# A change to a kernel

A Trainium2 kernel in raw Bass. Each change is traced through the code before it is run; then its result is given, and at the end why.

## The inputs

From the reference program:

~~~python
D_MODEL = 1024
BATCH = 1
SEQ = 256
DEPTH = 2
N_HEADS = 8
HEAD_DIM = 64
QK_WIDTH = 2 * N_HEADS * HEAD_DIM
V_WIDTH = N_HEADS * 2 * HEAD_DIM
Q_BLOCK = 128
ATTN_SCALE = HEAD_DIM ** -0.5
CONV_WIDTH = 31
D_FF = 3584
N_EXPERTS = 8
TOP_K = 2
PLE_DIM = 256
N_EVEN = (DEPTH + 1) // 2
N_ODD = DEPTH // 2
NORM_EPS = 1e-6
LN_EPS = 1e-5
kernel_name = 'hybrid_diffattn_conformer_moe_ple'
~~~

The reference program's inputs, by name, type and shape:

~~~text
x: float32 [1, 256, 1024]
p: float32 [2, 1, 256, 256]
mix_norm_g: float32 [2, 1024]
ffn_norm_g: float32 [2, 1024]
attn_w_qkv: float32 [1, 1024, 3072]
attn_w_o: float32 [1, 1024, 1024]
attn_g_q: float32 [1, 2, 64]
attn_g_k: float32 [1, 2, 64]
attn_lam_q1: float32 [1, 64]
attn_lam_k1: float32 [1, 64]
attn_lam_q2: float32 [1, 64]
attn_lam_k2: float32 [1, 64]
attn_g_sub: float32 [1, 128]
conv_w_pw1: float32 [1, 1024, 2048]
conv_b_pw1: float32 [1, 2048]
conv_w_dw: float32 [1, 31, 1024]
conv_b_dw: float32 [1, 1024]
conv_ln_g: float32 [1, 1024]
conv_ln_b: float32 [1, 1024]
conv_w_pw2: float32 [1, 1024, 1024]
conv_b_pw2: float32 [1, 1024]
ffn_w_gate: float32 [1, 1024, 3584]
ffn_w_up: float32 [1, 1024, 3584]
ffn_w_down: float32 [1, 3584, 1024]
moe_w_router: float32 [1, 1024, 8]
moe_b_router: float32 [1, 8]
moe_w_gate: float32 [1, 8, 1024, 3584]
moe_w_up: float32 [1, 8, 1024, 3584]
moe_w_down: float32 [1, 8, 3584, 1024]
ple_w_proj: float32 [2, 256, 1024]
ple_norm_g: float32 [2, 1024]
ple_gate_norm_g: float32 [2, 1024]
ple_w_gate: float32 [2, 1024, 1024]
~~~

## The kernel

This version passes the check below. Parts that the changes do not touch are left out, as marked.

~~~python
from contextlib import ExitStack
import concourse.bass as bass
from concourse import mybir
F32 = mybir.dt.float32
F32R = mybir.dt.float32r
I32 = mybir.dt.int32
ACT = mybir.ActivationFunctionType
ALU = mybir.AluOpType
AX = mybir.AxisListType.X
P = 128
CW = 512
UNIT = 2 * CW
# ... lines 13 to 15 left out
CG = 32
RING = 14
SPLIT = 4
def program(nc, x, p, mix_norm_g, ffn_norm_g, attn_w_qkv, attn_w_o, attn_g_q, attn_g_k,
# ... lines 20 to 24 left out
    _, S, D = x.shape
    T = S // P
    KT = D // P
    FF = ffn_w_gate.shape[2]
    STEPS = FF // CW
# ... lines 30 to 32 left out
    TAPS = conv_w_dw.shape[1]
    NQKV = attn_w_qkv.shape[2] // CW
    NO = D // CW
    LIGHT = P // 2
# ... lines 37 to 39 left out
    EXTRA = P // 4
# ... lines 41 to 52 left out
    U_FFN = U_WO + 4 * NO
    JOB = 3 * STEPS * 4
    U_PROJ0 = U_FFN + JOB - 4
# ... lines 56 to 64 stand in the diff
    wpw1, wpw2 = conv_w_pw1[0], conv_w_pw2[0]
    with ExitStack() as ctx:
        def sb(name, shape, dt=F32, to=ctx):
# ... lines 68 to 74 stand in the diff
        ident = sb("identity", [P, P])
        iota = sb("iota", [P, P])
        ones = sb("ones", [P, P])
        vecs = sb("column_vectors", [P, 96])
        small = sb("small", [P, 160])
        rbias = sb("router_bias", [P, NE])
# ... lines 81 to 89 stand in the diff
            ("lambda_vectors", [P, 4, HD], F32), ("stacked_identity", [P, CG], F32))
# ... lines 91 to 97 stand in the diff
        ahi, alo = overlay(("act_hi", [P, KT, S], F32R), ("act_lo", [P, KT, S], F32R))
        prob, amix, amixT, ident_r, mask_r = overlay(("prob", [P, 3, 2, 3 * P], F32), ("mixed_prob", [P, 2, 3 * P], F32),
# ... lines 100 to 106 left out
        sg, hid, hThi, hTlo, ysb, sel, selg, selT = overlay(
            ("silu_gate", [P, T, CW], F32), ("hidden", [P, T, CW], F32),
            ("hidden_T_hi", [P, T, CW], F32R), ("hidden_T_lo", [P, T, CW], F32R),
            ("expert_out", [P, D], F32), ("one_hot", [P, T, P], F32),
            ("one_hot_gated", [P, T, P], F32), ("one_hot_gated_T", [P, S], F32))
        _, hTf, _, selgl, _, hidl, sell = overlay(
            ("before_hidden_T", [P, 2 * T * CW], F32), ("hidden_T", [P, 4, P], F32),
# ... lines 114 to 120 stand in the diff
        sg_row, hid_row, hThi_row, hTlo_row = row_of(sg), row_of(hid), row_of(hThi), row_of(hTlo)
        cT, cy, csq = overlay(("conv_in_T", [P, KT, TAPS + S], F32), ("conv_out_T", [P, KT, S], F32),
                              ("conv_square", [P, KT, S], F32))
        emb, _, sgm, gbc, pThi, pTlo = overlay(
            ("embedding", [P, T, D], F32), ("beside_hidden_T", [P, D], F32), ("gate_sigmoid", [P, T, CW], F32),
# ... lines 126 to 135 stand in the diff
        def w4(b):
            at = W4_AT + b % 4 * TAPG * P
            return shared[:, at:at + TAPG * P].rearrange("p (k n) -> p k n", k=TAPG)
        ps = ctx.enter_context(nc.psum_tensor("psum", [P, 8, CW], F32))
# ... lines 140 to 154 left out
        piece_in = [sem(f"piece_in{i}") for i in range(RING)]
        hi_done = sem("hi_done")
        lo_done = sem("lo_done")
        unit_used = sem("unit_used")
# ... lines 159 to 164 left out
        g_in = sem("g_in")
# ... lines 166 to 176 left out
        x_half = sem("x_half")
# ... lines 178 to 184 left out
        alo_done = sem("alo_done")
# ... lines 186 to 208 left out
        pT_ready = sem("pT_ready")
        pThi_done = sem("pThi_done")
        pTlo_done = sem("pTlo_done")
        e_sq = sem("e_sq")
        e_std = sem("e_std")
        e_done = sem("e_done")
# ... lines 215 to 238 left out
        hf_done = sem("h_rows_done")
        sel_done = sem("one_hot_done")
        rows_ready = sem("gathered_rows_ready")
# ... lines 242 to 267 left out
        y_done = sem("y_done")
        sc_ready = sem("scatter_ready")
        sc_done = sem("scatter_added")
        scl_ready = sem("extra_scatter_ready")
        scl_done = sem("extra_scatter_added")
# ... lines 273 to 278 stand in the diff
            if s == 3:
                return slice(f * P, (f + 1) * P)
            at = f // 2 * 2 * P
            return slice(at + f % 2, at + 2 * P, 2)
        def after(n, per, j):
            return n if j is None else j * per + n
# ... lines 285 to 292 left out
        BGATE = [0, 16, 48, 64]
        BUP = [8, 24, 56, 68]
        BDOWN = [32, 40, 72, 80]
        HALF = BGATE[2]
# ... lines 297 to 300 left out
            def to(self, n):
                while self.next < n:
                    self.one(self.next, self.j)
                    self.next += 1
# ... lines 305 to 315 left out
        def raw(u):
            return ring[:, (u // 2) % RING, (u % 2) * UNIT:(u % 2 + 1) * UNIT]
# ... lines 318 to 325 left out
        def _(sp):
            def load(piece, src, j, kt=4):
                slot = piece % RING
                if piece >= RING:
                    sp.wait_ge(lo_done, after(2 * (piece - RING) + 2, JOB, j))
                dst = ring[:, slot, :].rearrange("p (t n) -> p t n", t=kt)
                sp.dma_start(dst, src).then_inc(piece_in[slot], 16)
# ... lines 333 to 336 left out
            def feed_forward(first, wg, wu, wd, j=None, proj=None):
                def rows(at, s):
# ... lines 339 to 369 left out
            def rows(at, wd, s, j):
# ... lines 371 to 374 left out
            def expert(first, wg, wu, wd, j=None):
                for s in range(3):
                    wide(first + GATE[s] // 2, wg, s, j)
                    if s:
                        rows(first + DOWN[s - 1] // 2, wd, s - 1, j)
                    wide(first + UP[s] // 2, wu, s, j)
                columns(first + GATE[3] // 2, wg, STEPS - 1, j)
                columns(first + UP[3] // 2, wu, STEPS - 1, j)
                rows(first + DOWN[2] // 2, wd, 2, j)
                rows(first + DOWN[3] // 2, wd, 3, j)
            def big_half(h, wg, wu, wd):
                first, j = U_MOE // 2, 1 + h
# ... lines 387 to 403 left out
            sp.wait_ge(consts_in, 16 * N_CONSTS)
# ... lines 405 to 408 left out
            feed_forward(U_FFN // 2, ffn_w_gate[0], ffn_w_up[0], ffn_w_down[0],
                         proj=ple_w_proj[0])
            for c in range(NO):
                columns((U_GATE0 + 4 * c) // 2, ple_w_gate[0], c)
            for i, c in enumerate((0, 2, 1, 3)):
# ... lines 414 to 419 stand in the diff
            def weights_of(column):
                e = sp.snap(sp.value_load(jtab[0:1, column], min_val=0, max_val=NE - 1))
                return [w[0, bass.ds(e, 1), :, :].rearrange("a k n -> (a k) n")
                        for w in (moe_w_gate, moe_w_up, moe_w_down)]
            big = weights_of(slice(1, 2))
            big_half(0, *big)
            expert((U_MOE + HALF) // 2, *weights_of(slice(2, 3)), 1)
# ... lines 427 to 434 stand in the diff
                for t in range(T):
                    sp.wait_ge(out_ready, T * c + t + 1)
                    sp.dma_start(out[0, t * P:(t + 1) * P, c * CW:(c + 1) * CW],
                                 xres[:, t, c * CW:(c + 1) * CW]).then_inc(stored, 16)
            sp.wait_ge(stored, 16 * NO * T)
        @block.gpsimd
        def _(pool):
# ... lines 442 to 453 left out
            for i, src in enumerate((attn_lam_q1, attn_lam_k1, attn_lam_q2, attn_lam_k2)):
                pool.dma_start(lamv[:, i, :], src.broadcast_to([P, HD])).then_inc(late_in, 16)
            pool.dma_start(wr[:, :, :], moe_w_router[0].rearrange("(t p) e -> p t e", p=P)).then_inc(late_in, 16)
            pool.dma_start(rbias[:, :], moe_b_router.broadcast_to([P, NE])).then_inc(late_in, 16)
# ... lines 458 to 474 stand in the diff
                pe.wait_ge(lo_done, after(u + 1, JOB, j))
            def three(dst, ahi_, alo_, bhi_, blo_, first, last, **kw):
                pe.matmul(dst, ahi_, bhi_, start=first, stop=False, **kw)
                pe.matmul(dst, ahi_, blo_, start=False, stop=False, **kw)
                return pe.matmul(dst, alo_, bhi_, start=False, stop=last, **kw)
            def linear_unit(u, i, banks, tiles, j=None, ah=ahi, al=alo):
                wait_unit(u, j)
                s = u % SPLIT
                for k in range(2):
                    kt = 2 * i + k
                    cols = slice(k * CW, (k + 1) * CW)
                    for t in range(tiles):
                        rows = slice(t * P, (t + 1) * P)
# ... lines 488 to 490 left out
            def linear_tiles(first, banks, j):
                for t in range(T):
                    rows = slice(t * P, (t + 1) * P)
# ... lines 494 to 515 left out
            def x_transpose(update, half, banks=4):
                pe.wait_ge(x_half, 2 * (update - 1) + half + 1)
                transpose_half(xres, half, banks)
            def linear(u0, c0, chunks, stage, update=None):
                for c in range(chunks):
                    if c0 + c >= 2:
                        pe.wait_ge(chunk_free, c0 + c - 1)
                    for i in range(4):
# ... lines 524 to 529 stand in the diff
                pe.wait_ge(h_done, after(n, STEPS, i))
# ... lines 531 to 535 left out
            def down(u, n, s, tiles, j, i, side=lambda place: None):
                pe.wait_ge(hTlo_done, after(n, STEPS, i))
# ... lines 538 to 655 left out
            def p_transpose(i, bank):
                pe.wait_ge(p_in, 32 + 16 * i)
                for k in range(2):
                    for t in range(T):
# ... lines 660 to 680 stand in the diff
                    pe.wait_ge(alo_done, 8 + 2)
                    p_transpose(0, 4)
# ... lines 683 to 694 stand in the diff
            def gate(u_gate, stage, j, late, banks=4, last=False):
                for c in range(NO):
                    if last and c == NO - 1:
                        linear_tiles(u_gate + 4 * c, banks + 2 * c, j)
                        break
                    for n in range(4):
                        if c == 0:
                            pe.wait_ge(alo_done, 4 * stage + max(n, 1) + 1)
# ... lines 703 to 736 left out
            for ch in range(KT):
# ... lines 738 to 741 left out
                for k in range(TAPG):
                    for g in range(4):
                        rows = slice(g * CG, (g + 1) * CG)
# ... lines 745 to 750 left out
            for b in range(KT):
                pe.wait_ge(csq_done, b // 2 + 1)
# ... lines 753 to 761 stand in the diff
                        last = pe.matmul(ps[:, 0, 2 * t * NE:2 * (t + 1) * NE], a[:, kt, rows], wr2[:, kt, :],
# ... lines 763 to 768 stand in the diff
            pe.matmul(ps[:, 1, NE:2 * NE], ones[:, :], m[:, 0, :], start=False, stop=True,
# ... lines 770 to 773 left out
            def gather_rows(slots, bank):
                if slots == LIGHT:
                    for t in range(T):
                        for half in range(2):
                            last = pe.matmul(ps[half * LIGHT:(half + 1) * LIGHT, bank, :], sel[:, t, 0:LIGHT],
                                             hrow[:, t, half * CW:(half + 1) * CW], start=t == 0, stop=t == T - 1)
                    last.then_inc(rows_ready, 2)
                else:
                    for half in range(2):
                        for t in range(T):
                            last = pe.matmul(ps[:, bank + half, :], sel[:, t, :], hrow[:, t, half * CW:(half + 1) * CW],
                                             start=t == 0, stop=t == T - 1)
                        last.then_inc(rows_ready, 1)
            def gather_transpose(slots, bank, n, j):
                for half in range(1 if slots == LIGHT else 2):
                    pe.wait_ge(rows_done, after(n + (2 if slots == LIGHT else half + 1), 2, j))
                    for k in range(4):
# ... lines 791 to 800 stand in the diff
                for t in range(T):
                    last = pe.transpose(ps[:, bank, t * P:(t + 1) * P], selg[:, t, :], ident[:, :])
                last.then_inc(selT_ready, 1)
            def next_rows(j, slots, bank=6):
                pe.wait_ge(selT_done, j + 1)
                pe.wait_ge(sel_done, j + 2)
                gather_rows(slots, bank)
# ... lines 808 to 815 stand in the diff
                    return GROUPS + BETWEEN + n if between else after(GROUPS + n, GROUPS, j)
                def wait_raw(u):
                    slot = (u // 2) % RING
                    pe.wait_ge(piece_in[slot],
# ... lines 820 to 834 left out
                def light_linear(unit, s, bank, middle=None):
                    for i in range(UNITS[s]):
# ... lines 837 to 842 left out
                        if s == 0 and unit == GATE[0] and i == 3 and pair is not None:
# ... lines 844 to 848 left out
                            pe.sem_inc(unit_used, JOB)
# ... lines 850 to 854 left out
                def light_down(s):
                    pe.wait_ge(ghThi_done, step(s + 1))
                    per = UNITS[s] // 2
# ... lines 858 to 868 stand in the diff
                    pe.wait_ge(gsilu_done, step(s))
                    if s == 2 and (last_job or between):
                        pe.wait_ge(selT_done, done + 1)
                    light_linear(GATE[s], s, 0, s - 1 if s else None)
                    if s == 0:
                        pe.wait_ge(sc_done, 4 * done + 4)
# ... lines 875 to 880 stand in the diff
                    next_rows(j, P)
                light_down(2)
                light_transpose(3)
                if not (last_job or between):
                    gather_transpose(P, 6, 2, j)
                light_down(3)
                pe.wait_ge(y_done, 2 * done + 2)
# ... lines 888 to 892 left out
            def small_job(j):
# ... lines 894 to 916 left out
                def small_down(s):
                    pe.wait_ge(ghTlo_done, step(s + 1))
                    for kt in range(UNITS[s]):
# ... lines 920 to 922 left out
                        rows = slice(kt * P, (kt + 1) * P)
# ... lines 924 to 941 left out
            def big_half(h):
# ... lines 943 to 1012 left out
                def down_section(s):
                    pe.wait_ge(ghTlo_done, GROUPS + seen + s + 1)
                    def main(kt):
                        rows = slice(kt * P, (kt + 1) * P)
# ... lines 1017 to 1082 left out
            def big_extra_scatter():
                pe.wait_ge(yl_done, 1)
                pe.wait_ge(y_done, 6)
                for half in range(2):
# ... lines 1087 to 1093 stand in the diff
            big_extra_scatter()
            pe.wait_ge(tab_done, 1)
            pairs, last = job_counts(pe)
# ... lines 1097 to 1107 stand in the diff
        @block.scalar
        def _(act):
            def split_hi(u, j):
                act.wait_ge(piece_in[(u // 2) % RING],
                            after(16 * (u // 2 // RING + 1), 16 * (JOB // 2 // RING), j))
                if u >= SPLIT:
                    act.wait_ge(unit_used, after(u - SPLIT + 1, JOB, j))
                act.activation(whi[:, u % SPLIT, :], raw(u), ACT.Copy).then_inc(hi_done, 1)
            split = Splitter(split_hi)
            own = Order(act, act_seq)
            rows = [(V_MIX, mix_norm_g, 16), (V_FFN, ffn_norm_g, 16), (V_PLEG, ple_gate_norm_g, 16),
                    (V_BPW1, conv_b_pw1, 16), (V_BDW, conv_b_dw, 8), (V_LNG, conv_ln_g, 8),
                    (V_LNB, conv_ln_b, 8)]
            for at, src, n in rows:
                act.dma_start(kT[at:at + n, 0, 0:P], src.rearrange("l (c n) -> (l c) n", n=P)
                              ).then_inc(consts_in, 16)
# ... lines 1124 to 1133 stand in the diff
                act.activation(std, ssum, ACT.Sqrt, bias=eps, scale=1.0 / D).then_inc(std_done, 1)
            def hi_half(tp, half, gain, banks=4):
# ... lines 1136 to 1161 left out
            for c in range(NQKV):
                q = U_QKV + 4 * c + 3
                pair = ps[:, 2 * (c % 2):2 * (c % 2) + 2, :]
# ... lines 1165 to 1251 left out
            act.wait_ge(pT_ready, 1)
            act.activation(pThi[:, :, :], ps[:, 4, :].rearrange("p (k n) -> p k n", k=2),
                           ACT.Copy).then_inc(pThi_done, 1)
# ... lines 1255 to 1262 stand in the diff
                                         ACT.Square, accum_out=hsq[:, t:t + 1])
                own.step(ins)
                act.activation(hstd[:, 0:2], hsq[:, 0:2], ACT.Sqrt, bias=eps, scale=1.0 / D).then_inc(e_std, 1)
            def gate_sigmoid(i, c, q, j, banks=4):
# ... lines 1267 to 1269 left out
                for t in range(T):
                    if by_tile and t == 0:
                        act.wait_ge(tile_done, 1)
                    elif by_tile or t == 0:
                        act.wait_ge(unit_used, after(q + 1, JOB, j))
# ... lines 1275 to 1278 left out
            square_half(2, 0)
            hi_half(12, 0, vec(V_PLEG))
            split.to(q + 4)
            square_half(2, 1)
# ... lines 1283 to 1289 stand in the diff
            split.to(q + 4)
            gate_sigmoid(0, 0, q, None)
            split.to(q + 6)
            square_half(3, 0)
# ... lines 1294 to 1329 left out
            for b in range(4):
                act.wait_ge(cent_done, b + 1)
                act.activation(csq[:, 2 * b:2 * b + 2, :], cy[:, 2 * b:2 * b + 2, :],
                               ACT.Square).then_inc(csq_done, 1)
            act.wait_ge(var_ready, 1)
            act.activation(xn[:, 0, CW:CW + S], ps[:, 3, 0:S], ACT.Sqrt, bias=lneps,
                           scale=1.0 / D).then_inc(cstd_done, 1)
            for b in range(KT):
                act.wait_ge(cn_done, b // 2 + 1)
                act.activation(csq[:, b, :], cy[:, b, :], ACT.Silu, bias=vecs[:, V_LNB + b:V_LNB + b + 1],
                               scale=vecs[:, V_LNG + b:V_LNG + b + 1]).then_inc(cs_done, 1)
# ... lines 1341 to 1350 stand in the diff
            act.activation(small[:, 140:142], small[:, 138:140], ACT.Exp).then_inc(r_step, 1)
            def gather_hi(n, j):
                for b in range(2):
                    act.wait_ge(xe_ready, after(n + b + 1, 2, j))
                    act.activation(xehi[:, 4 * b:4 * b + 4, :],
                                   ps[:, 6 + b, :].rearrange("p (k n) -> p k n", k=4),
                                   ACT.Copy).then_inc(xehi_done, 1)
            def rows_copy(slots, bank, n, j):
                if slots == LIGHT:
                    act.wait_ge(rows_ready, after(n + 2, 2, j))
                    act.activation(rows_g[:, 0, :], ps[:, bank, :], ACT.Copy).then_inc(rows_done, 2)
                else:
                    for half in range(2):
                        act.wait_ge(rows_ready, after(n + half + 1, 2, j))
                        act.activation(rows_g[:, half, :], ps[:, bank + half, :], ACT.Copy).then_inc(rows_done, 1)
            def gather_light(n, j, bank=7, last_alone=False):
                act.wait_ge(xe_ready, after(n + 2, 2, j))
# ... lines 1368 to 1379 stand in the diff
                def hidden_T(s):
                    act.wait_ge(ghT_ready, step(s + 1))
                    n = UNITS[s] // 2
                    act.activation(hTf[:, 0:n, :], ps[:, 2, 0:n * P].rearrange("p (f n) -> p f n", f=n),
                                   ACT.Copy).then_inc(ghThi_done, 1)
                act.sem_inc(hi_done, JOB)
                for s in range(GROUPS):
                    if s:
                        hidden_T(s - 1)
                    cols = UNITS[s] * HW // 4
                    act.wait_ge(lo_done, after(first + GATE[s] + UNITS[s], JOB, unit_job))
                    act.wait_ge(gh_done, step(s))
                    act.activation(sg_row[:, 0:cols], ps[:, 0, 0:cols], ACT.Silu).then_inc(gsilu_done, 1)
                    if s == 1:
                        act.wait_ge(selT_ready, done + 1)
                        act.activation(selT[:, :], ps[:, 2 if last_job else 6, 0:S], ACT.Copy).then_inc(selT_done, 1)
                if not (last_job or between):
                    rows_copy(P, 6, 2, j)
# ... lines 1398 to 1403 stand in the diff
                act.wait_ge(lo_done, after(first + JOB, JOB, unit_job))
                act.activation(ysb[:, 0:CW], ps[:, 3, :], ACT.Copy).then_inc(y_done, 2)
                if not last_job:
                    split.to(split.next + 2)
# ... lines 1408 to 1438 left out
            def big_half(h):
# ... lines 1440 to 1483 left out
                rows_copy(LIGHT, 1, 2, 1 + h)
                split.to(U_MOE + BDOWN[two] + 4)
                small_hi(two)
                extra_T(two)
# ... lines 1488 to 1494 stand in the diff
            act.wait_ge(unit_used, U_MOE + 3 * JOB)
            for half in range(2):
                act.activation(ysb[:, half * CW:(half + 1) * CW], ps[:, 4 + half, :],
                               ACT.Copy).then_inc(y_done, 1)
            act.wait_ge(tab_done, 1)
            pairs, last = job_counts(act)
# ... lines 1501 to 1519 stand in the diff
            for c in range(NO):
                split.to(U_END)
                gate_sigmoid(1, c, U_GATE1 + 4 * c + 3, last, 0)
        @block.vector
        def _(dve):
            def split_lo(u, j):
                dve.wait_ge(hi_done, after(u + 1, JOB, j))
                dve.tensor_tensor(wlo[:, u % SPLIT, :], raw(u), whi[:, u % SPLIT, :].bitcast(F32),
# ... lines 1528 to 1536 stand in the diff
                dve.wait_ge(ssq_a, 2 * r)
# ... lines 1538 to 1580 left out
            for c in range(NQKV):
                q = U_QKV + 4 * c + 3
                pair = ps[:, 2 * (c % 2):2 * (c % 2) + 2, :]
# ... lines 1584 to 1676 left out
            def feed_forward(u0, n0, j, job):
# ... lines 1678 to 1703 left out
                dve.wait_ge(unit_used, after(u, JOB, j))
# ... lines 1705 to 1708 left out
            dve.wait_ge(pThi_done, 1)
            dve.tensor_tensor(pTlo[:, :, :], ps[:, 4, :].rearrange("p (k n) -> p k n", k=2),
# ... lines 1711 to 1717 stand in the diff
                    dve.wait_ge(g_in, 32)
                for t in range(T):
                    n = own.add(dve.scalar_tensor_tensor(
                        emb[:, t, :], ps[:, banks + 2 * t:banks + 2 * t + 2, :].rearrange("p b n -> p (b n)"),
# ... lines 1722 to 1728 stand in the diff
                    own.step(dve.tensor_tensor(emb[:, t, cols], emb[:, t, cols], sgm[:, t, :], ALU.mult))
                    if t == T - 1:
                        dve.sem_inc(chunk_free, 1)
                    ins = dve.tensor_tensor(xres[:, t, cols], xres[:, t, cols], emb[:, t, cols], ALU.add)
                    if i:
                        ins.then_inc(out_ready, 1)
                    else:
                        n = own.add(ins)
                if not i:
                    own.wait(n)
                    dve.sem_inc(x_half, 1)
                    dve.wait_ge(x_half, 2 * (r - 1) + c + 1)
# ... lines 1741 to 1813 left out
            for b in range(4):
                pair = cy[:, 2 * b:2 * b + 2, :]
# ... lines 1816 to 1822 left out
            for b in range(4):
                dve.wait_ge(ahi_done, 20 + b + 1)
                dve.tensor_tensor(alo[:, 2 * b:2 * b + 2, :], csq[:, 2 * b:2 * b + 2, :],
                                  ahi[:, 2 * b:2 * b + 2, :].bitcast(F32), ALU.subtract).then_inc(alo_done, 1)
# ... lines 1827 to 1831 left out
            q = U_PW2 + 3
            split.to(q + 4)
            add_half(0, q, 0, 4)
# ... lines 1835 to 1841 stand in the diff
            square_half(4, 1)
            lo_half(6, 1, vec(V_FFN + KT))
            root(4)
            dve.wait_ge(g_in, 16)
            for t in range(T):
                dve.scalar_tensor_tensor(hrow[:, t, :], xres[:, t, :], rstd[:, t:t + 1], ysb[:, :],
                                         ALU.mult, ALU.mult).then_inc(hf_done, 1)
# ... lines 1849 to 1909 left out
            keymax, entries, over, pairs, need = (few[:, i:i + 1] for i in range(5))
# ... lines 1911 to 1974 left out
            for i, (_, dst) in enumerate(rows_of):
                n = own.add(dve.reduce_sum(dst, grid(1 + i), AX))
            own.wait(n)
            n = own.add(dve.tensor_scalar(jpos[:, :, 1:NCOL], jpos[:, :, 1:NCOL], -FAR, None, ALU.add))
# ... lines 1979 to 1984 stand in the diff
                    dve.tensor_tensor(xelo[:, 4 * b:4 * b + 4, :],
                                      ps[:, 6 + b, :].rearrange("p (k n) -> p k n", k=4),
                                      xehi[:, 4 * b:4 * b + 4, :].bitcast(F32),
                                      ALU.subtract).then_inc(xelo_done, 1)
            dve.sem_inc(sc_done, 4)
            dve.sem_inc(gh_done, GROUPS)
            dve.sem_inc(ghTlo_done, GROUPS)
# ... lines 1992 to 1994 left out
            def scatter_add(j, banks):
                for k in range(4):
                    half, t = (k % 2, k // 2) if banks[0] in (1, 4) else (k // 2, k % 2)
                    dve.wait_ge(sc_ready, 4 * j + k + 1)
# ... lines 1999 to 2005 stand in the diff
                dve.sem_inc(ghTlo_done, GROUPS)
                for s in range(GROUPS):
                    cols = UNITS[s] * HW // 4
                    dve.wait_ge(gsilu_done, step(s + 1))
                    dve.wait_ge(lo_done, after(first + UP[s] + UNITS[s], JOB, unit_job))
                    dve.wait_ge(ghT_ready, step(s))
                    dve.tensor_tensor(hid_row[:, 0:cols], sg_row[:, 0:cols], ps[:, 1, 0:cols],
                                      ALU.mult).then_inc(gh_done, 1)
                    if s == 2:
                        following()
                if gathered is not None:
                    gather_lo(gathered)
                if not between:
                    dve.wait_ge(lo_done, after(first + JOB, JOB, unit_job))
# ... lines 2020 to 2092 left out
            def big_extra_scatter():
# ... lines 2094 to 2096 left out
                for q in range(NQ):
                    rows = slice(q * EXTRA, (q + 1) * EXTRA)
# ... lines 2099 to 2126 left out
            pairs, last = job_counts(dve)
            with dve.Fori(0, pairs) as i:
# ... lines 2129 to 2132 left out
                split.j, split.next = 2 * i + 4, U_MOE
                split.to(U_MOE + 2)
                scatter_add(j, (4, 5, 3, 2))
# ... lines 2136 to 2146 stand in the diff
                dve.wait_ge(sc_ready, 4 * last + (2 * half + 2))
                cols = xres[:, :, half * CW:(half + 1) * CW]
                dve.tensor_tensor(cols, cols, ps[:, 2 * half:2 * half + 2, :], ALU.add).then_inc(x_half, 1)
            split.next = U_GATE1
            for half in range(2):
                split.to(U_GATE1 + half + 1)
                lo_half(7, half, vec(V_PLEG + KT), 0)
# ... lines 2154 to 2165 stand in the diff
          "conv_w_pw2", "conv_b_pw2", "ffn_w_gate", "ffn_w_up", "ffn_w_down",
          "moe_w_router", "moe_b_router", "moe_w_gate", "moe_w_up", "moe_w_down",
          "ple_w_proj", "ple_norm_g", "ple_gate_norm_g", "ple_w_gate"]
# ... lines 2169 to 2182 left out
~~~

## The check

Each version is built for the chip and then run in the instruction-level simulator with its race detector on. The run must end, and the outputs must be finite and agree with the reference within bounds. A version can fail by a data race, a semaphore race, a deadlock, NaN or inf, wrong values, a read of memory that it has not written, or a refusal by the build. The simulator fills memory that was never written with NaN and refuses most reads of bytes that still belong to an earlier tile.

## Change 1, to the kernel above

~~~diff
--- before.py
+++ after.py
@@ -56,9 +56,9 @@
     U_GATE0 = U_FFN + JOB + 2
     U_PW1 = U_GATE0 + 4 * NO
     U_PW2 = U_PW1 + 16
-    U_MOE = U_PW2 + 4 * NO
-    U_PROJ1 = U_MOE
-    U_GATE1 = U_PROJ1 + 2 + JOB
+    U_PROJ1 = U_PW2 + 4 * NO
+    U_MOE = U_PROJ1 + 2
+    U_GATE1 = U_MOE + JOB
     U_END = U_GATE1 + 4 * NO
     C_QKV, C_WO, C_GATE0, C_PW1, C_PW2, C_GATE1 = 0, 6, 8, 10, 14, 16
     wqkv, wo = attn_w_qkv[0], attn_w_o[0]
@@ -68,7 +68,11 @@
             return to.enter_context(nc.sbuf_tensor(name, shape, dt))
         def sem(name):
             return ctx.enter_context(nc.semaphore(name))
+        def overlay(*specs):
+            with ExitStack() as phase:
+                return [sb(name, shape, dt, phase) for name, shape, dt in specs]
         ring = sb("weight_ring", [P, RING, 2 * UNIT])
+        emb1, = overlay(("embedding_1", [P, T, D], F32))
         whi = sb("weight_hi", [P, SPLIT, UNIT], F32R)
         wlo = sb("weight_lo", [P, SPLIT, UNIT], F32R)
         xres = sb("residual", [P, T, D])
@@ -81,9 +85,6 @@
         jpos = sb("job_positions", [P, T, NCOL])
         jgate = sb("job_gates", [P, T, NCOL])
         jtab = sb("job_table", [1, NCOL + 2], I32)
-        def overlay(*specs):
-            with ExitStack() as phase:
-                return [sb(name, shape, dt, phase) for name, shape, dt in specs]
         taps, mask, upper, wr, wr2, lamv, ident4 = overlay(
             ("conv_taps", [P, KT * TAPG * 4], F32), ("causal_mask", [P, P], F32), ("strict_upper", [P, P], F32),
             ("router_raw", [P, KT, NE], F32), ("router_hi_lo", [P, KT, 2 * NE], F32R),
@@ -91,7 +92,6 @@
         xel, sgl, hTl, selTl = overlay(
             ("extra_act", [P, KT, EXTRA], F32), ("extra_silu", [P, HW], F32), ("extra_hidden_T", [P, 2, P], F32),
             ("extra_one_hot_T", [P, S], F32))
-        pnat1, pTlo1 = overlay(("p_rows_1", [P, T, 2 * P], F32), ("p_T_lo_1", [P, 2, S], F32R))
         sb("late_region", [P, 2 * HW + KT * EXTRA + S])
         hrow, = overlay(("h_rows", [P, T, D], F32))
         xn = sb("normed", [P, T, D])
@@ -114,7 +114,8 @@
             ("between", [P, 2 * T * CW - 4 * P + CW], F32), ("extra_one_hot_gated", [P, T, P], F32),
             ("behind", [P, CW - T * P + 2 * T * P + S], F32),
             ("extra_hidden", [P, HW], F32), ("extra_one_hot", [P, T, EXTRA], F32))
-        _, pThi1 = overlay(("before_p_T_hi_1", [P, 2 * T * CW + 4 * P], F32), ("p_T_hi_1", [P, 2, S], F32R))
+        _, pT1, pnat1 = overlay(("before_p_T_1", [P, KT // 2 * (TAPS + S) + 4], F32), ("p_T_1", [P, 2, S], F32),
+                                ("p_rows_1", [P, T, 2 * P], F32))
         _, scratch = overlay(("before_scratch", [P, 2 * T * CW], F32), ("table_scratch", [P, 2 * T * CW], F32))
         xe = sg[:, 1, :].rearrange("p (k n) -> p k n", k=KT)
         row_of = lambda v: v[:, :, :].rearrange("p t n -> p (t n)")
@@ -126,10 +127,11 @@
             ("norm_row", [P, D], F32), ("p_T_hi", [P, 2, S], F32R), ("p_T_lo", [P, 2, S], F32R))
         _, pnat = overlay(("before_p_rows", [P, 5 * D], F32), ("p_rows", [P, T, 2 * P], F32))
         sb("stage_region", [P, KT * (TAPS + S) + 2 * KT * S])
-        X4_PIECE = U_MOE // 2 + 2
+        X4_PIECE = U_MOE // 2 + 1
         X4W = 4 * (TAPG - 1) + S
         X4_SLOT = X4_PIECE % RING
         assert X4_SLOT + 7 <= RING
+        kept = nc.dram_tensor("kept_embedding_1", [P, T * D], F32).ap()
         shared = ring[:, X4_SLOT:X4_SLOT + 7, :].rearrange("p s n -> p (s n)")
         x4 = shared[:, 0:KT * 4 * X4W].rearrange("p (b g n) -> p b g n", b=KT, g=4)
         W4_AT = KT * 4 * X4W
@@ -273,6 +275,8 @@
         dve_seq = sem("dve_seq")
         act_seq = sem("act_seq")
         tile_done = sem("gate_tile_done")
+        emb1_saved = sem("embedding_1_saved")
+        emb1_in = sem("embedding_1_in")
         out_ready = sem("out_ready")
         stored = sem("stored")
         def row_tile(f, s):
@@ -414,6 +418,7 @@
                 columns((U_PW1 + 4 * i) // 2, wpw1, c)
             for c in range(NO):
                 columns((U_PW2 + 4 * c) // 2, wpw2, c)
+            load(U_PROJ1 // 2, ple_w_proj[1].rearrange("(t p) n -> p t n", p=P), None, 2)
             expert(U_MOE // 2, moe_w_gate[0, 0], moe_w_up[0, 0], moe_w_down[0, 0])
             sp.wait_ge(tab_done, 1)
             _, last = job_counts(sp)
@@ -427,8 +432,10 @@
             big_half(1, *big)
             with sp.Fori(3, last) as j:
                 expert(U_MOE // 2, *weights_of(bass.ds(j, 1)), j)
-            load(U_PROJ1 // 2, ple_w_proj[1].rearrange("(t p) n -> p t n", p=P), last, 2)
-            expert(U_PROJ1 // 2 + 1, *weights_of(bass.ds(last, 1)), last)
+            expert(U_MOE // 2, *weights_of(bass.ds(last, 1)), last)
+            sp.wait_ge(emb1_saved, 16)
+            sp.wait_ge(rows_ready, after(2, 2, last))
+            sp.dma_start(xn[:, :, :], kept.rearrange("p (t n) -> p t n", t=T)).then_inc(emb1_in, 16)
             for c in range(NO):
                 columns((U_GATE1 + 4 * c) // 2, ple_w_gate[1], c, last)
             for c in range(NO):
@@ -458,17 +465,18 @@
             def embedding_inputs(i):
                 pool.dma_start((pnat, pnat1)[i][:, :, :], p[i, 0].rearrange("(t p) d -> p t d", p=P)).then_inc(p_in, 16)
                 if i:
-                    pool.wait_ge(x_half, 10)
+                    pool.wait_ge(alo_done, 24)
+                    pool.dma_start(ysb[:, :], ffn_norm_g[1:2, :].broadcast_to([P, D])).then_inc(g_in, 16)
+                    pool.wait_ge(hf_done, T)
                 pool.dma_start(gbc[:, :], ple_norm_g[i:i + 1, :].broadcast_to([P, D])).then_inc((p_in, g_in)[i], 16)
             pool.wait_ge(x_half, 1)
             embedding_inputs(0)
             pool.wait_ge(cn_done, 1)
             pool.dma_start(cT[:, 0:4, 0:2 * P], conv_b_pw2[0:1, :].rearrange("a (c n) -> a c n", c=4)
                            .broadcast_to([P, 4, 2 * P])).then_inc(b_in, 16)
-            pool.wait_ge(alo_done, 24)
-            pool.dma_start(ysb[:, :], ffn_norm_g[1:2, :].broadcast_to([P, D])).then_inc(g_in, 16)
-            pool.wait_ge(sc_ready, 12)
             embedding_inputs(1)
+            pool.wait_ge(e_done, 2)
+            pool.dma_start(kept.rearrange("p (t n) -> p t n", t=T), emb1[:, :, :]).then_inc(emb1_saved, 16)
         @block.tensor
         def _(pe):
             def wait_unit(u, j):
@@ -524,6 +532,8 @@
                         if c == 0:
                             pe.wait_ge(alo_done, 4 * stage + i + 1)
                         linear_unit(u0 + 4 * c + i, i, 2 * ((c0 + c) % 2), T)
+                        if update == 4 and c == 0 and i == 3:
+                            p_transpose(1, 7)
                         if update is not None and c == 1 and i == 1:
                             x_transpose(update, 0)
             def hidden_transpose(n, tiles, i):
@@ -660,21 +670,21 @@
                         last = pe.transpose(ps[:, bank, k * S + t * P:k * S + (t + 1) * P],
                                             (pnat, pnat1)[i][:, t, k * P:(k + 1) * P], ident[:, :])
                 last.then_inc(pT_ready, 1)
-            def p_part(u, j, i, k, t, banks):
+            def p_part(u, j, k, t, banks):
                 wait_unit(u + k, j)
                 s = (u + k) % SPLIT
                 for half in range(2):
                     rows, cols = slice(t * P, (t + 1) * P), slice(half * CW, (half + 1) * CW)
-                    last = three(ps[:, banks + 2 * t + half, :], (pThi, pThi1)[i][:, k, rows],
-                                 (pTlo, pTlo1)[i][:, k, rows],
+                    last = three(ps[:, banks + 2 * t + half, :], pThi[:, k, rows],
+                                 pTlo[:, k, rows],
                                  whi[:, s, cols], wlo[:, s, cols], k == 0, k == 1)
                 return last
-            def p_project(u, j, i, banks):
-                pe.wait_ge(pTlo_done, i + 1)
+            def p_plain(t, half):
                 for k in range(2):
-                    for t in range(T):
-                        last = p_part(u, j, i, k, t, banks)
-                    last.then_inc(unit_used, 1 + i * k * JOB)
+                    pe.wait_ge(piece_in[U_PROJ1 // 2 % RING], 16 * (U_PROJ1 // 2 // RING + 1))
+                    last = pe.matmul(ps[:, 4 + 2 * t + half, :], pT1[:, k, t * P:(t + 1) * P],
+                                     raw(U_PROJ1 + k)[:, half * CW:(half + 1) * CW], start=k == 0, stop=k == 1)
+                return last
             def dense_side(place):
                 if place == -1:
                     x_transpose(1, 1)
@@ -683,12 +693,12 @@
                 if place == STEPS:
                     pe.wait_ge(pTlo_done, 1)
                     pe.wait_ge(silu_done, STEPS)
-                    p_part(U_PROJ0, None, 0, 0, 0, 0)
+                    p_part(U_PROJ0, None, 0, 0, 0)
                 if place == STEPS + 1:
-                    p_part(U_PROJ0, None, 0, 1, 0, 0)
+                    p_part(U_PROJ0, None, 1, 0, 0)
                     pe.wait_ge(hTlo_done, STEPS)
                     for k in range(2):
-                        p_part(U_PROJ0, None, 0, k, 1, 0).then_inc(unit_used, 1)
+                        p_part(U_PROJ0, None, k, 1, 0).then_inc(unit_used, 1)
                 if place == STEPS + 4:
                     x_transpose(2, 0)
             feed_forward(U_FFN, 0, None, None, dense_side, gap=2)
@@ -753,9 +763,12 @@
                 last = pe.matmul(ps[:, 3, 0:S], ones[:, :], csq[:, b, :], start=b == 0, stop=b == KT - 1)
             last.then_inc(var_ready, 1)
             linear(U_PW2, C_PW2, NO, 5, update=4)
+            pe.wait_ge(pThi_done, 2)
             x_transpose(4, 1)
             for kt in range(KT):
                 pe.wait_ge(alo_done, 24 + kt // 2 + 1)
+                if kt == KT // 2 - 1:
+                    p_plain(0, 0)
                 for t in range(T):
                     rows = slice(t * P, (t + 1) * P)
                     for a in (ahi, alo):
@@ -763,6 +776,8 @@
                                          start=kt == 0 and t == 0 and a is ahi, stop=kt == KT - 1 and a is alo,
                                          skip_group_check=True)
             last.then_inc(log_ready, 1)
+            p_plain(0, 1)
+            p_plain(1, 0)
             pe.wait_ge(rm_done, 1)
             m = small[:, 112:128].rearrange("p (t e) -> p t e", t=T)
             pe.matmul(ps[:, 1, 0:2 * NE], upper[:, :], m, start=True, stop=False, skip_group_check=True)
@@ -791,10 +806,12 @@
                         last = pe.transpose(ps[:, bank + half, k * P:(k + 1) * P],
                                             rows_g[:, half, k * P:(k + 1) * P], ident[:, :])
                     last.then_inc(xe_ready, 2 if slots == LIGHT else 1)
+            p_plain(1, 1).then_inc(lo_done, 2)
+            pe.sem_inc(unit_used, 2)
             pe.wait_ge(hf_done, T)
             pe.wait_ge(sel_done, 1)
-            gather_rows(LIGHT, 6)
-            gather_transpose(LIGHT, 7, 0, None)
+            gather_rows(LIGHT, 2)
+            gather_transpose(LIGHT, 2, 0, None)
             pe.sem_inc(ghT_ready, GROUPS)
             def select_transpose(j, bank=6):
                 pe.wait_ge(selg_done, j + 1)
@@ -808,8 +825,8 @@
             def full_scatter(half, t):
                 pe.matmul(ps[:, 2 + 2 * half + t, :], selT[:, t * P:(t + 1) * P],
                           ysb[:, half * CW:(half + 1) * CW], start=True, stop=True).then_inc(sc_ready, 1)
-            def light_job(j, last_job=False, pair=None, between=False):
-                first = U_MOE + (HALF if between else 2 if last_job else 0)
+            def light_job(j, last_job=False, pair=None, between=False, embedding=False):
+                first = U_MOE + (HALF if between else 0)
                 unit_job, done = (1, 1) if between else (j, j)
                 halves = [slice(half * LIGHT, (half + 1) * LIGHT) for half in range(2)]
                 def step(n):
@@ -858,11 +875,7 @@
                     for kt in range(UNITS[s]):
                         wide_unit(first + DOWN[s] + kt, hTf[:, kt % per, halves[kt // per]], 3,
                                   s == 0 and kt == 0, s == 3 and kt == UNITS[3] - 1)
-                if last_job:
-                    p_transpose(1, 7)
-                    pe.wait_ge(sc_done, 4 * j + 4)
-                    p_project(U_PROJ1, j, 1, 4)
-                elif pair is None:
+                if pair is None:
                     pe.sem_inc(unit_used, JOB)
                 pe.wait_ge(xe_done, j + 2)
                 for s in range(GROUPS):
@@ -875,6 +888,8 @@
                     if s in (1, 2):
                         light_down(s - 1)
                     if s == 1:
+                        if embedding:
+                            pe.wait_ge(e_done, 2)
                         select_transpose(done, 2 if last_job else 6)
                     light_linear(UP[s], s, 1)
                 if not (last_job or between):
@@ -1087,7 +1102,7 @@
                     for t in range(T):
                         pe.matmul(ps[:, 2 + 2 * half + t, :], selTl[:, t * P:(t + 1) * P],
                                   hid_row[:, half * CW:(half + 1) * CW], start=True, stop=True).then_inc(scl_ready, 1)
-            light_job(0)
+            light_job(0, embedding=True)
             big_half(0)
             light_job(2, between=True)
             big_half(1)
@@ -1097,11 +1112,7 @@
             with pe.Fori(0, pairs) as i:
                 light_job(2 * i + 3, pair=i)
                 small_job(2 * i + 4)
-            for half in range(2):
-                pe.wait_ge(y_done, 4 * pairs + (half + 5))
-                for t in range(T):
-                    full_scatter(half, t)
-            light_job(last, last_job=True)
+            light_job(last, last_job=True, pair=pairs)
             for half in range(2):
                 x_transpose(5, half, 0)
             gate(U_GATE1, 7, last, lambda c: None, 0, last=True)
@@ -1124,10 +1135,10 @@
             for at, src in ((V_GQ, attn_g_q), (V_GK, attn_g_k)):
                 act.dma_start(kT[at:at + 1, 0, 0:P], src.rearrange("l c n -> l (c n)")).then_inc(consts_in, 16)
             act.dma_start(kT[V_GSUB:V_GSUB + 1, 0, 0:P], attn_g_sub).then_inc(consts_in, 16)
-            def square_half(r, half):
+            def square_half(r, half, into=xn):
                 act.wait_ge(x_half, 2 * (r - 1) + half + 1)
                 cols = slice(half * CW, (half + 1) * CW)
-                act.activation(xn[:, 0, cols], xres[:, 0, cols], ACT.Square,
+                act.activation(into[:, 0, cols], xres[:, 0, cols], ACT.Square,
                                accum_out=ssq[:, 2 * half:2 * half + 1]).then_inc(ssq_a, 1)
             def root(r):
                 act.wait_ge(sum_done, r)
@@ -1255,8 +1266,7 @@
             root(1)
             act.wait_ge(rstd_done, 1)
             feed_forward(U_FFN, 0, None, None)
-            def embed_root(i, u_proj, j, banks=0, squares=emb):
-                act.wait_ge(unit_used, after(u_proj + 2, JOB, j))
+            def embed_root(banks=0, squares=emb):
                 for t in range(T):
                     ins = act.activation(squares[:, t, :],
                                          ps[:, banks + 2 * t:banks + 2 * t + 2, :].rearrange("p b n -> p (b n)"),
@@ -1283,7 +1293,8 @@
             split.to(q + 5)
             hi_half(12, 1, vec(V_PLEG))
             root(2)
-            embed_root(0, U_PROJ0, None)
+            act.wait_ge(unit_used, U_PROJ0 + 2)
+            embed_root()
             split.to(q + 6)
             act.wait_ge(rstd_done, 2)
             q = U_GATE0 + 3
@@ -1341,10 +1352,15 @@
                 if b % 2:
                     act.wait_ge(cs_done, b + 1)
                     act.activation(ahi[:, b - 1:b + 1, :], csq[:, b - 1:b + 1, :], ACT.Copy).then_inc(ahi_done, 1)
-            split.to(U_MOE)
+            split.to(U_PW2 + 6)
+            act.wait_ge(pT_ready, 2)
+            act.activation(pT1[:, :, :], ps[:, 7, :].rearrange("p (k n) -> p k n", k=2), ACT.Copy).then_inc(pThi_done, 1)
+            split.to(U_PROJ1)
+            split.next = U_MOE
             square_half(4, 0)
             hi_half(20, 0, vec(V_FFN + KT))
             square_half(4, 1)
+            act.sem_inc(hi_done, 2)
             hi_half(20, 1, vec(V_FFN + KT))
             root(4)
             act.wait_ge(r_step, 1)
@@ -1368,12 +1384,14 @@
                 act.activation(xe.rearrange("p (h k) n -> p k h n", h=2),
                                ps[:, bank, :].rearrange("p (k h n) -> p k h n", k=4, h=2),
                                ACT.Copy).then_inc(xe_done, 1 if last_alone else 2)
-            rows_copy(LIGHT, 6, 0, None)
-            gather_light(0, None)
+            rows_copy(LIGHT, 2, 0, None)
+            gather_light(0, None, 2)
+            act.wait_ge(lo_done, U_PROJ1 + 2)
+            embed_root(4, emb1)
             act.sem_inc(gsilu_done, GROUPS)
             act.sem_inc(ghThi_done, GROUPS)
-            def light_job(j, last_job=False, between=False):
-                first = U_MOE + (HALF if between else 2 if last_job else 0)
+            def light_job(j, last_job=False, between=False, embedding=False):
+                first = U_MOE + (HALF if between else 0)
                 unit_job, done = (1, 1) if between else (j, j)
                 def step(n):
                     return GROUPS + BETWEEN + n if between else after(GROUPS + n, GROUPS, j)
@@ -1398,6 +1416,8 @@
                 hidden_T(3)
                 if not (last_job or between):
                     gather_hi(2, j)
+                if embedding:
+                    act.wait_ge(emb1_saved, 16)
                 if not last_job:
                     split.j, split.next = (2, U_MOE + HALF) if between else (j + 1, U_MOE)
                     split.to(split.next + 2)
@@ -1488,7 +1508,7 @@
                 gather_light(2, 1 + h, 0, last_alone=h == 1)
                 split.to(U_MOE + BDOWN[two] + UNITS[two])
                 act.wait_ge(big_lo_done, BDOWN[two] + UNITS[two])
-            light_job(0)
+            light_job(0, embedding=True)
             big_half(0)
             light_job(2, between=True)
             big_half(1)
@@ -1501,19 +1521,14 @@
             with act.Fori(0, pairs) as i:
                 light_job(2 * i + 3)
                 small_job(2 * i + 4)
-            act.wait_ge(pT_ready, 2)
-            act.activation(pThi1[:, :, :], ps[:, 7, :].rearrange("p (k n) -> p k n", k=2),
-                           ACT.Copy).then_inc(pThi_done, 1)
-            split.j, split.next = last, U_PROJ1
-            split.to(U_PROJ1 + 2)
-            embed_root(1, U_PROJ1, last, 4, xn)
+            split.j = last
             light_job(last, last_job=True)
             split.next = U_GATE1
             split.to(U_GATE1 + 3)
             for half in range(2):
                 hi_half(24, half, vec(V_PLEG + KT), 0)
             for half in range(2):
-                square_half(5, half)
+                square_half(5, half, emb)
             split.to(U_GATE1 + 4)
             root(5)
             act.wait_ge(rstd_done, 5)
@@ -1528,9 +1543,9 @@
                                   ALU.subtract).then_inc(lo_done, 1)
             split = Splitter(split_lo)
             own = Order(dve, dve_seq)
-            def square_half(r, half):
+            def square_half(r, half, into=xn):
                 cols = slice(half * CW, (half + 1) * CW)
-                dve.tensor_tensor_reduce(out=xn[:, 1, cols], in0=xres[:, 1, cols], in1=xres[:, 1, cols],
+                dve.tensor_tensor_reduce(out=into[:, 1, cols], in0=xres[:, 1, cols], in1=xres[:, 1, cols],
                                          scale=1.0, scalar=0.0, op0=ALU.mult, op1=ALU.add,
                                          accum_out=ssq[:, 2 * half + 1:2 * half + 2]).then_inc(ssq_d, 1)
             def root(r):
@@ -1711,7 +1726,7 @@
                               pThi[:, :, :].bitcast(F32), ALU.subtract).then_inc(pTlo_done, 1)
             root(1)
             feed_forward(U_FFN, 0, None, None)
-            def embed_norm(i, banks=0):
+            def embed_norm(i, banks=0, emb=emb):
                 dve.wait_ge(e_std, i + 1)
                 own.step(dve.reciprocal(hrstd[:, 0:2], hstd[:, 0:2]))
                 if i:
@@ -1722,7 +1737,7 @@
                         hrstd[:, t:t + 1], gbc[:, :], ALU.mult, ALU.mult))
                 own.wait(n)
                 dve.sem_inc(e_done, 1)
-            def gated_add(i, c, r):
+            def gated_add(i, c, r, emb=emb):
                 cols = slice(c * CW, (c + 1) * CW)
                 for t in range(T):
                     dve.wait_ge(sgm_done, 4 * i + 2 * c + t + 1)
@@ -1835,7 +1850,7 @@
             dve.sem_inc(chunk_free, 1)
             square_half(4, 0)
             q += 4
-            split.to(U_MOE)
+            split.to(U_PROJ1)
             lo_half(6, 0, vec(V_FFN + KT))
             add_half(1, q, 2, 4)
             dve.sem_inc(chunk_free, 1)
@@ -1979,6 +1994,7 @@
             own.step(dve.tensor_copy(jtab[0:1, :], trow[0:1, :]))
             dve.sem_inc(tab_done, 1)
             own.wait(n)
+            embed_norm(1, 4, emb1)
             def gather_lo(seen):
                 for b in range(2):
                     dve.wait_ge(xehi_done, seen + (b + 1))
@@ -1999,7 +2015,7 @@
                     cols = xres[:, t, half * CW:(half + 1) * CW]
                     dve.tensor_tensor(cols, cols, ps[:, banks[k], :], ALU.add).then_inc(sc_done, 1)
             def light_job(j, following, gathered=None, last_job=False, between=False):
-                first = U_MOE + (HALF if between else 2 if last_job else 0)
+                first = U_MOE + (HALF if between else 0)
                 unit_job = 1 if between else j
                 def step(n):
                     return GROUPS + BETWEEN + n if between else after(GROUPS + n, GROUPS, j)
@@ -2136,11 +2152,7 @@
                 split.to(U_MOE + 4)
                 small_job(2 * i + 4)
             scatter_add(2 * pairs + 2, (2, 3, 4, 5))
-            dve.wait_ge(pThi_done, 2)
-            dve.tensor_tensor(pTlo1[:, :, :], ps[:, 7, :].rearrange("p (k n) -> p k n", k=2),
-                              pThi1[:, :, :].bitcast(F32), ALU.subtract).then_inc(pTlo_done, 1)
-            split.j, split.next = last, U_PROJ1
-            split.to(U_PROJ1 + 2)
+            split.j = last
             one_hot_gated(bass.ds(last, 1), LIGHT)
             light_job(last, lambda: None, last_job=True)
             for half in range(2):
@@ -2154,12 +2166,12 @@
             split.to(U_GATE1 + 4)
             dve.wait_ge(x_half, 10)
             for half in range(2):
-                square_half(5, half)
+                square_half(5, half, emb)
             root(5)
-            embed_norm(1, 4)
+            dve.wait_ge(emb1_in, 16)
             for c in range(NO):
                 split.to(U_END)
-                gated_add(1, c, 6)
+                gated_add(1, c, 6, xn)
 INPUTS = ["x", "p", "mix_norm_g", "ffn_norm_g", "attn_w_qkv", "attn_w_o", "attn_g_q", "attn_g_k",
           "attn_lam_q1", "attn_lam_k1", "attn_lam_q2", "attn_lam_k2", "attn_g_sub",
           "conv_w_pw1", "conv_b_pw1", "conv_w_dw", "conv_b_dw", "conv_ln_g", "conv_ln_b",
~~~

### Trace

1. The diff, in order:
- Unit numbers: `U_PROJ1` moves before `U_MOE`, and the last job loses its 2 extra units.
- `overlay` moves up, and `emb1` is laid over the bytes that `whi` takes next.
- `pnat1` and `pT1` move into the stage region. `pTlo1` and `pThi1` go. `X4_PIECE` uses +1. `kept` is a new DRAM tensor.
- SP loads the projection piece before expert 0, and reloads `kept` into `xn` in the last job.
- Pool loads both norm rows early and saves `emb1`.
- PE: `p_transpose(1, 7)`, `p_plain` into banks 4-7, first gather in bank 2, `e_done` gate, last scatter through `pair=pairs`.
- ACT and DVE: `pT1` copy, early `embed_root`/`embed_norm`, squares of step 5 into `emb`, `gated_add` on `xn`.

2. Unit numbers. QKV takes 24 units and WO 8, so `U_FFN`=32, JOB=84, `U_PW1`=126, `U_PW2`=142, `U_PROJ1`=150, `U_MOE`=152, `U_GATE1`=236. The projection is piece 75, slot 5, threshold 16*(5+1)=96. `X4_PIECE` = 76+1 = 77, the same as the old 75+2, slot 7, and 7+7=14 meets the assert. JOB//2=42 is three turns of the ring. The load of piece 77 waits inside left-out lines.

3. Does `emb1` destroy weights? It is 2*1024*4 = 8 KiB, and `whi` holds four 4 KiB slots, so it covers slots 0 and 1. Their last units are 148 and 149. ACT writes squares only after `lo_done` reaches 152, from `p_plain(1, 1).then_inc(lo_done, 2)`, behind the PW2 matmuls in PE's queue; the Trainium skill says MATMULs complete in program order. Split_lo of 149 fed those matmuls. The next writer is unit 152 of job 1, slot 0, issued after `act.wait_ge(emb1_saved, 16)`. Both edges exist.

4. Counter bookkeeping. `hi_done`: 150 real increments, then `act.sem_inc(hi_done, 2)`. It sits behind `square_half(4, 1)`, which waits x_half 8; DVE raises that after add_half of unit 149, so waits for 150 are already past. `lo_done`: PE adds 2 after needing 150. `unit_used`: PE's +2 comes after `rm_done`, which follows DVE's wait for 150. All three stand at 152 as job 0 starts, equal to `U_MOE`.

5. Stage region, in floats. cT spans 0-2296 with rows of 287. `pT1` starts at 4*287+4=1152 and ends at 1664; `pnat1` spans 1664-2176. The bias DMA into cT ends at 3*287+256=1117, below 1152. cy begins at 2296. The pnat1 load follows `cn_done` 1, which needs the variance over all eight channel blocks, so cT is spent.
The table scratch, 2048-4096, covers the tail of `pnat1`. The transposes precede the router matmuls whose last raises `log_ready`. The scratch lines themselves are left out, but the tables depend on the logits. `pT1` lies in `hid` (1024-2048), first written in job 0 after `p_plain(1, 1)`. `xe` is 512-1024, disjoint.

6. Norm row. `gbc` starts at 2048+1024+1024=4096, the same bytes as `ysb`. Could the second load overwrite the FFN row while hrow is computed? `pool.wait_ge(hf_done, T)` stands between, and T=2 increments come from the two hrow instructions. `g_in` 16 and 32 are therefore ordered too. Job 0's ysb copy comes after PE passes `pe.wait_ge(e_done, 2)`, behind embed_norm's reads.

7. PSUM. `p_transpose(1, 7)` follows unit 145; PW2 uses banks 0-1 then 2-3. ACT copies bank 7, and `pe.wait_ge(pThi_done, 2)` precedes `x_transpose(4, 1)`, which needs banks 6-7. p_in is 16+16+16=48, matching 32+16.
`p_plain(0, 0)` writes bank 4 at kt=3 after alo_done 24+2=26, which is the end of half 0's reads. Banks 5 and 6 come after kt=7 waited for 28; bank 7 likewise. The inner `last` is local, so `log_ready` stays on a router matmul. Plain fp32 operands `pT1` and `raw` agree in type.

8. First gather in bank 2. Bank 2 last held PW2 chunk 1, read before x_half 8. PE fills it, ACT copies after rows_ready 2, the transpose waits rows_done 2, and ACT reads again before xe_done 2, which light job 0 awaits. Any routing matmul in the left-out lines near 770 cannot be checked. ACT and DVE read banks 4-7 for the embedding in turn through e_std. Job 0 touches banks 0-3 until `select_transpose(0, 6)`, held by e_done 2.

9. Cycle check. ACT reaches pT_ready 2 after splitting up to unit 147; PE needs only 142-145 for it. DVE waits for unit 148's hi, which ACT issues next. DVE's embed_norm needs e_std 2, hence ACT's gather copies, hence sel_done 1 and hf_done, both from earlier DVE work as in the former order (one_hot line left out). Pool needs hf_done, then e_done 2. No loop appears.

10. Reload into xn. `hrow` is an overlay immediately before `xn`, so they share bytes. Is hrow still read? rows_ready is 2 for job 0 and 2j+2 for job j; SP waits `after(2, 2, last)` = 2*last+2, the last gather's completion. Nothing gathers later. Squares of step 5 go to `emb` (0-2048), whose sg and hid readers precede x_half 9. DVE waits emb1_in 16 before `gated_add`. The DRAM write is ordered by emb1_saved 16.

11. Last scatter. The removed block waited `y_done` at 4*pairs+half+5. `light_job(last, ..., pair=pairs)` reaches the `pair is not None` branch used by loop trips; its scatter lines are left out, while `pe.sem_inc(unit_used, JOB)` is printed. With that branch, DVE's `scatter_add(2 * pairs + 2, (2, 3, 4, 5))` gets its four increments, and sc_done reaches 4*last+4. unit_used gains JOB once, because the `pair is None` branch is skipped. For pairs=0 the y_done thresholds are 5 and 6, the values of the big halves.

12. Small columns. ACT now writes `hsq` and `hstd` while DVE builds tables; their columns are unseen, so an alias with router columns cannot be excluded or shown.

13. Weighing. No printed line produces a fault. The riskiest access is ACT's write of `emb1` over `whi`, closed by `act.wait_ge(lo_done, U_PROJ1 + 2)` before it and `act.wait_ge(emb1_saved, 16)` after it. The remaining risk lies in left-out aliases. The forecast is that the check passes.

Verdict before the run: it passes the check (chance of passing: 79 in 100).

### Result

The version passed the check. It also gave the right result on a Trainium2 chip.

## Why change 1 passed

A near version failed with a data race:

~~~text
RaceCondition: Single-core race (core 0)
WRITE(weight_ring) without proper synchronization with prior op READ(weight_ring) which is PE instruction #2594, but this WRITE is only synchronized with PE instructions through #2591. The current op is SDMA packets on HWDGE queue of SP (qSPDynamicHW) engines 0,1,2,3,4,5,6,7,8,9,10,11,12,13,14,15 (#131 on engine 0).
Prior Instruction I-4301 :  PE Matmult wait:S[piece_in5]>=96 out=[dt.float32@psum_set+3072:[[4096, 128], [1, 512]]] in=[dt.float32@weight_ring_set+10240:[[28672, 128], [1, 512]], dt.float32@p_T_1_set+128:[[512, 128], [1, 128]]] start_tensor_calc=True stop_tensor_calc=False tile_size=(128, 128) tile_position=(0, 0) 
[cut]
~~~

From that version to this one:

~~~diff
--- before.py
+++ after.py
@@ -276,5 +276,4 @@
         act_seq = sem("act_seq")
         tile_done = sem("gate_tile_done")
-        emb1_ready = sem("embedding_1_ready")
         emb1_saved = sem("embedding_1_saved")
         emb1_in = sem("embedding_1_in")
@@ -808,6 +807,5 @@
                                             rows_g[:, half, k * P:(k + 1) * P], ident[:, :])
                     last.then_inc(xe_ready, 2 if slots == LIGHT else 1)
-            p_plain(1, 1).then_inc(emb1_ready, 1)
-            pe.sem_inc(lo_done, 2)
+            p_plain(1, 1).then_inc(lo_done, 2)
             pe.sem_inc(unit_used, 2)
             pe.wait_ge(hf_done, T)
@@ -1389,5 +1387,5 @@
             rows_copy(LIGHT, 2, 0, None)
             gather_light(0, None, 2)
-            act.wait_ge(emb1_ready, 1)
+            act.wait_ge(lo_done, U_PROJ1 + 2)
             embed_root(4, emb1)
             act.sem_inc(gsilu_done, GROUPS)
~~~

The tightest place is the reuse of ring slot 5. The projection is piece 75, and 75 % 14 = 5. The next piece there is 89, which `load` lets in at `lo_done` 2*75+2 = 152. The split brings the count only to 150, and PE adds the last 2. The passing line is `p_plain(1, 1).then_inc(lo_done, 2)`. The increment belongs to the last projection matmul. The Trainium skill's PSUM page says that engine-attached updates fire on completion and that matmuls complete in program order. So 152 means all four `p_plain` calls have read the slot.

The near version put `emb1_ready` on that matmul and raised `lo_done` with a separate `pe.sem_inc(lo_done, 2)`. The same page says that a sequencer instruction waits only for dispatch, so this does not prove that the last `p_plain` calls have read the slot. The message fits: ring offset 10240 = 5*2048 is slot 5, PSUM offset 3072 = 6*512 is bank 6, and `p_T_1_set+128` is k=0, t=1. That is the first matmul of `p_plain(1, 0)`, #2594, while SP's write was ordered with PE only through #2591. The write is likely piece 89, since the message gives a queue but no piece.

In the near version `emb1_ready` protected ACT's read of the sums and its write of `emb1` over `whi`, but not the ring slot. Now `act.wait_ge(lo_done, U_PROJ1 + 2)` rests on the same completed matmul.

The trace in hindsight. The forecast was right. Steps 3 and 4 came closest: step 3 quoted the deciding increment, but only for ACT's write of `emb1`, and step 4 only counted it to 152. Neither followed 152 to SP's overwrite of slot 5; step 3 used the completion order of matmuls only for the bytes of `whi`. Step 13 named the `emb1` over `whi` access as riskiest, whereas the near run shows the ring slot as a place that really breaks.



Steps 5, 8, 9, 11 and 12 leaned partly on left-out lines. The result settles their doubts about scratch, routing banks, one-hot order, the last scatter's waits and the `hsq`/`hstd` columns for the simulated run.

To carry over. When a ring piece is consumed raw and its slot is freed by a hand-made addition to the counter the loader waits on, check that the increment is attached to the last matmul that reads the slot or to a later one, not issued as a separate PE semaphore instruction with neither a wait that covers those reads nor an explicit drain before it.
